# A change to a kernel

A Trainium2 kernel in raw Bass. Each change is traced through the code before it is run; then its result is given, and at the end why.

## The inputs

From the reference program:

~~~python
D_MODEL = 2048
BATCH = 1
SEQ = 512
DEPTH = 1
MLSTM_HEADS = 4
MLSTM_HEAD_DIM = 256
D_MLSTM = MLSTM_HEADS * MLSTM_HEAD_DIM
CHUNK = 128
FOURIER_GROUPS = 4
FOURIER_GROUP_DIM = 256
D_FOURIER = FOURIER_GROUPS * FOURIER_GROUP_DIM
N_BRANCHES = 2
N_EXPERTS = 16
CAPACITY_FACTOR = 2
D_EXPERT = 1024
EPS = 1e-6
N_GATE_COLS = 4 * MLSTM_HEADS
N_IN = 4 * D_MLSTM + D_FOURIER + N_GATE_COLS + N_BRANCHES * D_MODEL
kernel_name = "hybrid_mlstm_fnet_ec_moe_encoder"
_drawn_inputs = setup_inputs
def setup_inputs(seed: int = 0) -> dict:
    key = jax.random.key(seed)
    ks = jax.random.split(key, 16)
    f32 = jnp.float32
    nrm = lambda k, shape, fan_in: jax.random.normal(k, shape, f32) * (fan_in ** -0.5)
    x = jax.random.normal(ks[0], (BATCH, SEQ, D_MODEL), f32)
    norm1_g = 1.0 + 0.02 * jax.random.normal(ks[1], (DEPTH, D_MODEL), f32)
    w_in = nrm(ks[2], (DEPTH, D_MODEL, N_IN), D_MODEL)
    b_i = 0.1 * jax.random.normal(ks[3], (DEPTH, 2, MLSTM_HEADS), f32)
    b_f = 3.0 + 3.0 * jax.random.uniform(ks[4], (DEPTH, 2, MLSTM_HEADS), f32)
    b_if = jnp.stack([b_i[:, 0], b_f[:, 0], b_i[:, 1], b_f[:, 1]], axis=1)
    mh_g = 1.0 + 0.02 * jax.random.normal(ks[5], (DEPTH, D_MLSTM), f32)
    w_a = nrm(ks[6], (DEPTH, D_MLSTM, D_MODEL), D_MLSTM)
    w_b = nrm(ks[7], (DEPTH, D_FOURIER, D_MODEL), D_FOURIER)
    w_out = nrm(ks[8], (DEPTH, D_MODEL, D_MODEL), D_MODEL)
    norm2_g = 1.0 + 0.02 * jax.random.normal(ks[9], (DEPTH, D_MODEL), f32)
    w_router = nrm(ks[10], (DEPTH, D_MODEL, N_EXPERTS), D_MODEL)
    w1 = nrm(ks[11], (DEPTH, N_EXPERTS, D_MODEL, D_EXPERT), D_MODEL)
    w3 = nrm(ks[12], (DEPTH, N_EXPERTS, D_MODEL, D_EXPERT), D_MODEL)
    w2 = nrm(ks[13], (DEPTH, N_EXPERTS, D_EXPERT, D_MODEL), D_EXPERT)
    final_g = 1.0 + 0.02 * jax.random.normal(ks[14], (D_MODEL,), f32)
    return {"x": x, "norm1_g": norm1_g, "w_in": w_in, "b_if": b_if, "mh_g": mh_g,
            "w_a": w_a, "w_b": w_b, "w_out": w_out, "norm2_g": norm2_g,
            "w_router": w_router, "w1": w1, "w3": w3, "w2": w2, "final_g": final_g}
def setup_inputs(seed=0):
    import zlib
    import numpy as np
    out = dict(_drawn_inputs(seed))
    spreads = {}
    factors = {'mh_g': 7.095, 'norm2_g': 4.323, 'final_g': 2.786}
    for name, (base, spread) in spreads.items():
        noise = np.random.default_rng([zlib.crc32(name.encode()), seed]).standard_normal(out[name].shape)
        drawn = base * np.exp(spread * noise) if base else spread * noise
        out[name] = __import__('jax').numpy.asarray(drawn.astype(out[name].dtype))
    for name, factor in factors.items():
        out[name] = (out[name] * factor).astype(out[name].dtype)
    return out
~~~

## The kernel

This version passes the check below. Parts that the changes do not touch are left out, as marked.

~~~python
from contextlib import ExitStack
import numpy as np
import concourse.bass as bass
from concourse import mybir
ACT = mybir.ActivationFunctionType
ALU = mybir.AluOpType
F32 = mybir.dt.float32
F32R = mybir.dt.float32r
BF16 = mybir.dt.bfloat16
AXX = mybir.AxisListType.X
ds = bass.ds
P = 128
SEQ, D = 512, 2048
NT, KD = SEQ // P, D // P
H, DH = 4, 256
DM = H * DH
KM = DM // P
N_GATE = 4 * H
E, CAP, FE = 16, 64, 1024
KF = FE // P
EPS = 1e-6
NB = 512
COL_Q, COL_K, COL_V, COL_O, COL_U = (DM * i for i in range(5))
COL_IF = 5 * DM
COL_GA = COL_IF + N_GATE
COL_GB = COL_GA + D
MASKED = -1e30
DENSE_RING, DENSE_AHEAD = 4, 3
C_ID, C_IOTA, C_PAIR, C_SELI, C_SELF, C_MASK, C_SELROW = 0, 128, 256, 320, 384, 448, 1472
C_END = C_SELROW + 8 * P
def shape_constants():
# ... lines 32 to 34 left out
    c[:, C_IOTA:C_IOTA + P] = np.arange(P) % CAP
    c[p, C_PAIR + p % CAP] = 1.0
    for h in range(H):
        for direction in range(2):
# ... lines 39 to 43 left out
    c[:, C_MASK:C_MASK + NB] = np.tile(later, (1, NT))
    c[:, C_MASK + NB:C_MASK + 2 * NB] = np.tile(later.T, (1, NT))
# ... lines 46 to 50 left out
def build(nc, x, norm1_g, w_in, b_if, mh_g, w_a, w_b, w_out, norm2_g, w_router, w1, w3, w2, final_g,
# ... lines 52 to 54 left out
    KB = 1024
    BASE = 16512
    def sb(name, kb, shape, dt=F32):
        return nc.alloc_sbuf_tensor_at(name, shape, dt, offset=BASE + int(kb * KB))
    def sem(name):
        return ctx.enter_context(nc.semaphore(name))
# ... lines 61 to 86 left out
    wgt = sb("wgt", 154.5, [P, 2, 2, NB])
    neg_m = sb("neg_m", 204, [64, NB])
    diag = sb("diag", 164.5, [P, 2, NB])
    a_col = sb("a_col", 9.75, [P, NT, 64])
    em_col = sb("em_col", 206, [P, NT, 64])
    sel_pair = sb("sel_pair", 162.5, [64, 4, P])
    r_g16 = sb("r_g16", 140.5, [N_GATE, NB])
    r_ones = sb("r_ones", 142.5, [64, NB])
    r_1 = sb("r_1", 144.5, [64, NB])
    r_2 = sb("r_2", 146.5, [64, NB])
    r_b = sb("r_b", 148.5, [64, NB])
    r_m = sb("r_m", 150.5, [64, NB])
    r_a = sb("r_a", 152.5, [64, NB])
    hm = sb("hm", 188, [P, KM, NB])
    merged = sb("merged", 108, [P, KD, NB])
    bh = sb("bh", 140, [P, KM, NB], F32R)
    bl = sb("bl", 156, [P, KM, NB], F32R)
    sig = sb("sig", 172, [P, 4, NB])
    x2 = sb("x2", 140, [P, NT, D])
    x2t = sb("x2t", 108, [P, KD, NB])
    gain = sb("gain", 76, [P, D])
    h2 = sb("h2", 12, [P, NT, D])
    logit = sb("logit", 5.75, [P, NT, E])
    work = sb("work", 88, [E, NB])
    picked = sb("picked", 90, [E, NB])
    place = sb("place", 86, [E, NB])
    e_ones = sb("e_ones", 3.75, [E, NB])
    top8 = sb("top8", 84, [E, 8])
    h2_parts = sb("h2_parts", 108, [P, NT, 2, D], BF16)
    h2_rest = sb("h2_rest", 92, [P, NT, D], BF16)
    aff = sb("aff", 204, [P, NT, E + 1])
    slot = sb("slot", 204.5, [P, NT, E + 1])
    gate = sb("gate", 205, [P, 1])
    stat = sb("stat", 205.25, [P, 48])
    ring_at = (172, 180, 188, 196, 28, 36)
    eraw = [sb(f"eraw{s}", kb, [P, D]) for s, kb in enumerate(ring_at)]
    elo = [sb(f"elo{s}", kb, [P, D], F32R) for s, kb in enumerate(ring_at)]
    ehi = sb("ehi", 44, [P, 3, D], F32R)
    act_s = sb("act_s", 68, [P, NB])
    onehot = sb("onehot", 70, [P, NT, P])
    onehot_b = sb("onehot_b", 72, [P, NT, CAP], BF16)
    h_f = sb("h_f", 73, [P, NB])
    xg = sb("xg", 76, [P, KD, P], F32R)
    ab = sb("ab", 84, [P, FE])
    hx = sb("hx", 88, [P, KF, P], F32R)
    onehot_t = sb("onehot_t", 1.75, [P, NB], F32R)
    scattered = sb("scattered", 5.75, [P, 2, NB])
    yh = sb("yh", 12, [P, D], F32R)
    yl = sb("yl", 20, [P, D], F32R)
    fgain = sb("fgain", 44, [P, D])
    junk_g = sb("junk_g", 60, [P, D])
    ps = ctx.enter_context(nc.psum_tensor("ps", [P, 8, NB], F32))
    ident = cst[:, C_ID:C_ID + P]
    iota = cst[:, C_IOTA:C_IOTA + P]
    pair_sum = cst[:, C_PAIR:C_PAIR + CAP]
    g1_col = small[:, 0:16]
    g2_col = small[:, 64:80]
    ss2_parts = small[:, 80:96]
    mh_col = small[:, 16:24]
    bif_col = small[0:N_GATE, 24:25]
    ss1 = small[:, 28:32]
    rs1 = small[:, 32:36]
    neg_half = small[:, 36:40]
    den = small[:, 40:48]
    ssh = small[:, 48:52]
# ... lines 152 to 155 left out
    def row_chunk(w, k, col, g):
        width = (w.shape[1] - col) // NB * NB
        block = w[k * P:(k + 2) * P, col:col + width].rearrange("(k p) (g n) -> p g k n", p=P, n=NB)
        return block[:, ds(g, 1)].rearrange("p g k n -> p (g k) n")
    A_N, C_N, D_N, E_N = 12, 32, 12, 16
    A_IT, C_IT, D_IT, E_IT = 2, 2, 4, 2
# ... lines 162 to 166 left out
    DENSE = E0 + E_N * E_IT
# ... lines 168 to 170 left out
    raw_in = [sem(f"raw_in{s}") for s in range(4)]
    hi_ready, lo_ready, chunk_used = sem("hi_ready"), sem("lo_ready"), sem("chunk_used")
    neg_half_set = sem("neg_half_set")
    ss1_ready, rs1_mid, rs1_ready = sem("ss1_ready"), sem("rs1_mid"), sem("rs1_ready")
# ... lines 175 to 196 left out
    x2t_mm, x2t_act, x2t_dve = sem("x2t_mm"), sem("x2t_act"), sem("x2t_dve")
    logit_mm, logit_added = sem("logit_mm"), sem("logit_added")
    sq2_ready, ss2_ready, rs2_mid, rs2_ready, h2_ready = (sem("sq2_ready"), sem("ss2_ready"), sem("rs2_mid"),
                                                          sem("rs2_ready"), sem("h2_ready"))
    part1_ready, rem1_ready, part2_ready, rest_ready = (sem("part1_ready"), sem("rem1_ready"), sem("part2_ready"),
                                                        sem("rest_ready"))
    rest_p_ready = sem("rest_p_ready")
    logit_scaled, negmax_ready, expl_ready, aff_ready = (sem("logit_scaled"), sem("negmax_ready"),
                                                         sem("expl_ready"), sem("aff_ready"))
    aff_t_mm, f_chain, slot_mm, slot_ready = sem("aff_t_mm"), sem("f_chain"), sem("slot_mm"), sem("slot_ready")
# ... lines 207 to 209 left out
    onehot_ready, gather_mm, xgh_ready, xgl_ready = (sem("onehot_ready"), sem("gather_mm"), sem("xgh_ready"),
                                                     sem("xgl_ready"))
    gate_g_mm, gate_ready, onehot_t_mm, onehot_t_ready = (sem("gate_g_mm"), sem("gate_ready"),
                                                          sem("onehot_t_mm"), sem("onehot_t_ready"))
    a_out, at_mm, a_tanh, silu_ready = sem("a_out"), sem("at_mm"), sem("a_tanh"), sem("silu_ready")
    b_out, bt_mm, h_ready, hh_ready, hl_ready = (sem("b_out"), sem("bt_mm"),
                                                              sem("h_ready"), sem("hh_ready"), sem("hl_ready"))
    yh_ready, yl_ready, sc_out_mm, acc_ready = (sem("yh_ready"), sem("yl_ready"),
                                                      sem("sc_out_mm"), sem("acc_ready"))
    fg_in, ss3_ready, rs3_mid, rs3_ready, fin_ready, out_written = (sem("fg_in"), sem("ss3_ready"), sem("rs3_mid"),
# ... lines 220 to 222 left out
    E_CH = 24
    RING, E_HI = len(eraw), 3
    @block.sync
    def _(sp):
        def load(n0, per, i, j, src, slots=1):
            n = n0 + j
            if n >= 4 and slots:
                sp.wait_ge(chunk_used, i * per + (n - 4 + slots))
            sp.dma_start(raw[:, n % 4], src).then_inc(raw_in[n % 4], 16)
        sp.dma_start(cst[:, 0:C_MASK], consts[:, 0:C_MASK]).then_inc(ident_in, 16)
        sp.wait_ge(x_in[1], 16)
        for j in range(4):
            load(A0, 0, 0, j, row_chunk(w_in, 2 * j, COL_U, 0))
        sp.dma_start(cst[:, C_MASK:C_END], consts[:, C_MASK:C_END]).then_inc(tables_in, 16)
        for i in range(A_IT):
            for j in range(4 if i == 0 else 0, 8):
                load(A0 + i * A_N, 0, 0, j, row_chunk(w_in, 2 * j, COL_U, i))
            for t in range(NT):
                load(A0 + i * A_N, 0, 0, 8 + t,
                     dft_token[t * P:(t + 1) * P, :].rearrange("p (k n) -> p k n", k=2))
        with sp.Fori(1, C_IT + 1) as turn:
            i = turn - 1
            for g, col in enumerate((COL_K, COL_Q, COL_V, COL_O)):
# ... lines 246 to 248 left out
        for base, col, w in ((D0, COL_GB, w_b), (D2, COL_GA, w_a)):
            with sp.Fori(1, D_IT + 1) as turn:
                i = turn - 1
                for j in range(8):
                    load(base, D_N, i, j, row_chunk(w_in, 2 * j, col, i), slots=2 if j == 7 else 1)
                for j in range(4):
                    load(base, D_N, i, 8 + j, row_chunk(w, 2 * j, 0, i), slots=0 if j == 0 else 1)
        with sp.Fori(1, E_IT + 1) as turn:
            i = turn - 1
            for g in range(2):
                for j in range(8):
                    load(E0, E_N, i, 8 * g + j, row_chunk(w_out, 2 * j, 0, i * 2 + g))
        def load_expert(n, c, used=True):
            if used:
                sp.wait_ge(echunk_used, n * E_CH + (c - RING + 1))
            if c < 16:
                w = w1 if c < 8 else w3
                k = 2 * (c % 8)
                src = w[ds(n, 1), k * P:(k + 2) * P, :].rearrange("e (k p) n -> p (e k) n", p=P)
                dst = eraw[c % RING].rearrange("p (k n) -> p k n", k=2)
            else:
                k = c - 16
                src = w2[ds(n, 1), k * P:(k + 1) * P, :].rearrange("e p n -> p (e n)")
                dst = eraw[c % RING][:]
            sp.dma_start(dst, src).then_inc(eraw_in[c % RING], 16)
        for c in range(E_CH):
            if c == 0:
                sp.wait_ge(merged_ready, 2 * D_IT)
            if c == 4:
                sp.wait_ge(rest_p_ready, 2)
            load_expert(0, c, used=c >= RING)
        with sp.Fori(2, E + 1) as turn:
            for c in range(E_CH):
                load_expert(turn - 1, c)
        for t in range(NT):
            sp.wait_ge(fin_ready, t + 1)
            sp.dma_start(out[t * P:(t + 1) * P, :], x2[:, t]).then_inc(out_written, 16)
        sp.wait_ge(out_written, 16 * NT)
    @block.scalar
    def _(act):
        copy = ACT.Copy
        def split_hi(n0, per, i, j):
            n = n0 + j
            act.wait_ge(raw_in[n % DENSE_RING], i * (per // DENSE_RING * 16) + 16 * (n // DENSE_RING + 1))
            if n >= DENSE_RING:
                act.wait_ge(chunk_used, i * per + (n - DENSE_RING + 1))
            act.activation(hi[:, n % DENSE_RING], raw[:, n % DENSE_RING], copy).then_inc(hi_ready, 1)
        for t in range(NT):
            act.dma_start(xin[:, t], x[t * P:(t + 1) * P, :]).then_inc(x_in[t], 16)
        act.dma_start(g1_col, norm1_g.rearrange("o (k p) -> p (o k)", p=P)).then_inc(vectors_in, 16)
        act.dma_start(g2_col, norm2_g.rearrange("o (k p) -> p (o k)", p=P)).then_inc(vectors_in, 16)
# ... lines 300 to 309 left out
        for k in range(KD):
            act.wait_ge(xt_mm, k + 1)
            act.activation(xh[:, k], ps[:, k % 8], copy, scale=g1_col[:, k:k + 1]).then_inc(xh_ready, 1)
            if k >= KD - DENSE_AHEAD - 1 and k < KD - 1:
                split_hi(A0, 0, 0, k - (KD - DENSE_AHEAD - 1))
        act.wait_ge(dft_in, 16)
        act.wait_ge(ss1_ready, NT)
        act.activation(dft_hi[:], dft_raw[:], copy).then_inc(dft_hi_ready, 1)
        act.activation(wif_h[:], wif[:], copy).then_inc(wif_hi_ready, 1)
        for i in range(A_IT):
            for j in range(A_N):
# ... lines 321 to 331 left out
                if i == 1 and j == 6:
                    act.wait_ge(rows_t, 1)
                    act.activation(a_col[:], ps[:, 7, 0:256].rearrange("p (t c) -> p t c", t=NT),
                                   copy).then_inc(cols_ready, 1)
                    act.activation(em_col[:], ps[:, 7, 256:512].rearrange("p (t c) -> p t c", t=NT), ACT.Exp,
                                   scale=-1.0).then_inc(cols_ready, 1)
                if j == 7:
                    act.wait_ge(chunk_used, A0 + i * A_N + 8)
                    for m in range(4):
                        act.activation(uh[:, m], ps[:, m], copy).then_inc(uh_ready, 1)
                    for b in range(8):
                        act.wait_ge(v_mm, 8 * i + b + 1)
                        act.activation(vh[:, b % 4, b // 4], ps[:, (4 + b) % 8], copy).then_inc(vh_ready, 1)
                if j == 11:
                    act.wait_ge(chunk_used, A0 + (i + 1) * A_N)
                    for m in range(2):
                        act.activation(uf[:, 4 * i + m], ps[:, 4 + m], copy).then_inc(uf_act, 1)
        def decay_weights(i, hh, ss):
            act.wait_ge(diag_ready, i * 4 + (2 * hh + 2))
# ... lines 351 to 363 left out
        def head_squares(i, hh, ts):
            for t in ts:
                act.wait_ge(pv_out, i * 8 + (4 * hh + t + 1))
                if t or hh:
                    act.wait_ge(ssh_ready, i * 8 + (4 * hh + t))
                act.activation(junk_h[:], hcomb[:, t], ACT.Square, scale=DH ** -0.5,
                               accum_out=ssh[:, t:t + 1]).then_inc(ssh_ready, 1)
        with act.Fori(0, C_IT) as i:
            for j in range(C_N):
                split_hi(C0, C_N, i, j + DENSE_AHEAD)
                if j == 7:
                    act.wait_ge(chunk_used, i * C_N + (C0 + 8))
                    for m in range(2):
                        act.activation(k_t[:, m], ps[:, 4 + m], copy).then_inc(kq_act, 1)
                if j == 15:
                    act.wait_ge(chunk_used, i * C_N + (C0 + 16))
                    for m in range(2):
                        act.activation(q_t[:, m], ps[:, m], copy).then_inc(kq_act, 1)
                if j in (17, 18):
                    decay_weights(i, 0, (0, 1) if j == 17 else (2, 3))
                if j == 23:
                    act.wait_ge(chunk_used, i * C_N + (C0 + 24))
                    for t in range(2):
                        act.activation(v_aug[:, t, :, 0:DH], ps[:, 4 + t].rearrange("p (h d) -> p h d", h=2),
                                       copy).then_inc(v_act, 1)
                if j in (24, 25):
                    head_squares(i, 0, (0, 1) if j == 24 else (2, 3))
# ... lines 391 to 394 left out
                if j == 31:
                    act.wait_ge(chunk_used, i * C_N + (C0 + 32))
                    for m in range(4):
                        act.activation(o_t[:, m], ps[:, 4 + m], ACT.Tanh, scale=0.5).then_inc(o_tanh, 1)
        for half, base in ((0, D0), (1, D2)):
            src = hm if half else uf
            if half:
                act.wait_ge(chunk_used, D2)
            else:
                act.wait_ge(mh_scaled, 1)
                act.wait_ge(hm_ready, 4 * C_IT)
                act.wait_ge(hn_t, 2 * C_IT)
            for k in range(KM):
                act.activation(bh[:, k], src[:, k], copy,
                               scale=mh_col[:, k:k + 1] if half else 0.5).then_inc(bh_ready, 1)
            if not half:
                act.wait_ge(bl_ready, KM)
            def gated_group(i, merge_from=None):
                for j in range(D_N):
                    split_hi(base, D_N, i, j + DENSE_AHEAD)
                    if j == 7:
                        act.wait_ge(chunk_used, i * D_N + (base + 8))
                        if half or not isinstance(i, int):
                            act.wait_ge(merged_ready, i + D_IT * half)
                        for m in range(4):
                            act.activation(sig[:, m], ps[:, m], ACT.Tanh, scale=0.5).then_inc(sig_tanh, 1)
                    if j >= 8 and merge_from is not None:
                        for k in range(3 * (j - 8), 3 * (j - 7)):
                            act.activation(xh[:, k], merged[:, k], copy).then_inc(mh_ready, 1)
            if half == 0:
                gated_group(0)
# ... lines 426 to 432 left out
        for k in range(12, KD):
            act.activation(xh[:, k], merged[:, k], copy).then_inc(mh_ready, 1)
        act.wait_ge(chunk_used, E0)
        for t in range(NT):
            act.dma_start(x2[:, t], x[t * P:(t + 1) * P, :]).then_inc(x2_in, 16)
        act.dma_start(wif[:], w_router.rearrange("(k p) n -> p k n", p=P)).then_inc(wr_in, 16)
        def squares(g):
            act.wait_ge(x2_ready, 4 * g + 4)
            for t in range(NT):
                n = 4 * g + t
                if n:
                    act.wait_ge(sq2_ready, n)
                act.activation(junk_f[:], x2[:, t, g * NB:(g + 1) * NB], ACT.Square,
                               accum_out=ss2_parts[:, n:n + 1]).then_inc(sq2_ready, 1)
        def transposed_act(g):
            for c in range(2):
                act.wait_ge(x2t_mm, 4 * g + c + 1)
                act.activation(x2t[:, 4 * g + c], ps[:, 4 * (g % 2) + c], copy).then_inc(x2t_act, 1)
        for g in range(4):
            for j in range(8):
                if 8 * g + j < 4 * 8 - DENSE_AHEAD:
                    split_hi(E0, 0, 0, 8 * g + j + DENSE_AHEAD)
                if g and j == 1:
                    squares(g - 1)
                if g and j == 3:
                    transposed_act(g - 1)
        act.wait_ge(chunk_used, DENSE)
        act.dma_start(gain[:], norm2_g[0:1, :].partition_broadcast(P)).then_inc(gain_in, 16)
        squares(3)
        transposed_act(3)
        for t in range(2):
            act.wait_ge(h2_ready, t + 1)
            if t == 0:
                act.wait_ge(logit_mm, 4)
            act.activation(h2_parts[:, t, 0], h2[:, t], copy).then_inc(part1_ready, 1)
        for t in range(NT):
            act.wait_ge(negmax_ready, 1)
            act.activation(logit[:, t], logit[:, t], ACT.Exp, bias=stat[:, 8 + t:9 + t],
                           accum_out=stat[:, 12 + t:13 + t]).then_inc(expl_ready, 1)
        for t in range(2, NT):
            act.wait_ge(h2_ready, t + 1)
            act.activation(h2_parts[:, t, 0], h2[:, t], copy).then_inc(part1_ready, 1)
        for t in range(NT):
            act.wait_ge(rem1_ready, t + 1)
            act.activation(h2_parts[:, t, 1], h2[:, t], copy).then_inc(part2_ready, 1)
        def split_ehi(n, c, first=False):
            act.wait_ge(eraw_in[c % RING], n * (E_CH // RING * 16) + 16 * (c // RING + 1))
            if not first:
                act.wait_ge(echunk_used, n * E_CH + (c - E_HI + 1))
            act.activation(ehi[:, c % E_HI], eraw[c % RING][:], copy).then_inc(ehi_ready, 1)
        def gathered_hi(n, half):
            act.wait_ge(gather_mm, 2 * n + (half + 1))
            act.activation(xg[:, 8 * half:8 * half + 8, 0:CAP], ps[:, half].rearrange("p (k n) -> p k n", k=8),
                           copy).then_inc(xgh_ready, 1)
        def onehot_bf16(n):
            act.wait_ge(onehot_ready, n + 1)
            act.activation(onehot_b[:], onehot[:, :, 0:CAP], copy).then_inc(onehot_b_ready, 1)
        act.wait_ge(logit_mm, 4)
        for c in range(E_HI):
            split_ehi(0, c, True)
        onehot_bf16(0)
        gathered_hi(0, 0)
        gathered_hi(0, 1)
        def expert(n, last):
            for c in range(E_CH):
                if c and not (last and c > E_CH - E_HI):
                    split_ehi(n, c + E_HI - 1)
                if 2 <= c <= 9:
                    for blk in (2 * c - 4, 2 * c - 3):
                        act.wait_ge(sc_out_mm, n * 16 + (blk + 1))
                        act.wait_ge(acc_ready, n * 16 + (blk - 1 + 2))
                        act.activation(scattered[:, blk % 2], ps[:, 4 + blk % 4], copy).then_inc(scat_out, 1)
                if c == 15:
                    act.wait_ge(echunk_used, n * E_CH + 16)
                    for b in range(2):
                        act.activation(ab[:, b * NB:(b + 1) * NB], ps[:, 2 + b], copy).then_inc(b_out, 1)
                    onehot_bf16(n + 1)
                    act.wait_ge(h_ready, n + 1)
                    act.activation(hx[:, :, 0:CAP], h_f[:].rearrange("p (k n) -> p k n", k=KF),
                                   copy).then_inc(hh_ready, 1)
                if c == 7:
                    act.wait_ge(echunk_used, n * E_CH + 8)
                    for b in range(2):
                        act.activation(ab[:, b * NB:(b + 1) * NB], ps[:, b], copy).then_inc(a_out, 1)
                if c == 9:
                    act.wait_ge(at_mm, n + 1)
                    act.activation(act_s[:], ps[:, 0], ACT.Tanh, scale=0.5).then_inc(a_tanh, 1)
                if c == 13:
                    act.wait_ge(onehot_t_mm, n + 1)
                    act.activation(onehot_t[:], ps[:, 1], copy).then_inc(onehot_t_ready, 1)
                if c == 19:
                    gathered_hi(n + 1, 0)
                if c == 22:
                    gathered_hi(n + 1, 1)
                if c == 23:
                    act.wait_ge(echunk_used, n * E_CH + E_CH)
                    act.wait_ge(gate_ready, n + 1)
                    for b in range(4):
                        act.activation(yh[:, b * NB:(b + 1) * NB], ps[:, 4 + b], copy,
                                       scale=gate[:, 0:1]).then_inc(yh_ready, 1)
        with act.Fori(0, E - 1) as n:
            expert(n, False)
# ... lines 535 to 544 left out
    def _(pool):
        pool.memset(neg_half, -0.5).then_inc(neg_half_set, 1)
        pool.memset(eps4, EPS).then_inc(neg_half_set, 1)
        for t in range(NT):
            pool.wait_ge(ss1_ready, t + 1)
            if t == 0:
                pool.wait_ge(neg_half_set, 2)
            pool.tensor_scalar(rs1[:, t:t + 1], ss1[:, t:t + 1], 1.0 / D, EPS, ALU.mult, ALU.add).then_inc(rs1_mid, 1)
            pool.wait_ge(rs1_mid, t + 1)
            pool.tensor_tensor(rs1[:, t:t + 1], rs1[:, t:t + 1], neg_half[:, 0:1], ALU.pow).then_inc(rs1_ready, 1)
        pool.wait_ge(dft_lo_ready, 1)
        pool.wait_ge(ul_ready, 4 * A_IT)
        pool.wait_ge(chunk_used, C0)
        pool.memset(v_aug[:, :, :, DH:DH + 1], 1.0).then_inc(ones_ready, 1)
        with pool.Fori(0, C_IT) as i:
            for hh in range(2):
                pool.wait_ge(ssh_ready, i * 8 + 4 * hh + 4)
                pool.tensor_tensor(rsh, ssh, eps4, ALU.add).then_inc(rsh_mid, 1)
                pool.wait_ge(rsh_mid, i * 2 + (hh + 1))
                pool.tensor_tensor(rsh, rsh, neg_half, ALU.pow).then_inc(rsh_ready, 1)
        pool.wait_ge(ss2_ready, 1)
        pool.tensor_scalar(stat[:, 4:8], stat[:, 0:4], 1.0 / D, EPS, ALU.mult, ALU.add).then_inc(rs2_mid, 1)
        pool.wait_ge(rs2_mid, 1)
        pool.tensor_tensor(stat[:, 4:8], stat[:, 4:8], neg_half, ALU.pow).then_inc(rs2_ready, 1)
        for t in range(NT):
            pool.wait_ge(part1_ready, t + 1)
            pool.tensor_tensor(h2[:, t], h2[:, t], h2_parts[:, t, 0], ALU.subtract).then_inc(rem1_ready, 1)
        for t in range(2, NT):
            pool.wait_ge(part2_ready, t + 1)
            pool.tensor_tensor(h2_rest[:, t], h2[:, t], h2_parts[:, t, 1], ALU.subtract).then_inc(rest_p_ready, 1)
        pool.wait_ge(rest_ready, 2)
        pool.memset(yh[:].bitcast(F32), 0.0).then_inc(yh_ready, 4)
        pool.memset(yl[:].bitcast(F32), 0.0).then_inc(yl_ready, 4)
        pool.wait_ge(aff_t_mm, 1)
        pool.memset(onehot_t[:].bitcast(F32), 0.0).then_inc(onehot_t_ready, 1)
        pool.wait_ge(x2_ready, 16)
        pool.sem_inc(acc_ready, 2)
        with pool.Fori(0, E) as n:
            for blk in range(16):
                t, b = blk // 4, blk % 4
                pool.wait_ge(scat_out, n * 16 + (blk + 1))
                dst = x2[:, t, b * NB:(b + 1) * NB]
                pool.tensor_tensor(dst, dst, scattered[:, blk % 2], ALU.add).then_inc(acc_ready, 1)
        for t in range(NT):
            pool.wait_ge(ss3_ready, t + 1)
            pool.tensor_scalar(stat[:, 4 + t:5 + t], stat[:, t:t + 1], 1.0 / D, EPS, ALU.mult,
                               ALU.add).then_inc(rs3_mid, 1)
            pool.wait_ge(rs3_mid, t + 1)
            pool.tensor_tensor(stat[:, 4 + t:5 + t], stat[:, 4 + t:5 + t], neg_half[:, 0:1],
                               ALU.pow).then_inc(rs3_ready, 1)
    @block.vector
    def _(dve):
        def split_lo(n0, per, i, j):
            n = n0 + j
            dve.wait_ge(hi_ready, i * per + (n + 1))
            at = n % DENSE_RING
            dve.tensor_tensor(lo[:, at], raw[:, at], hi[:, at].bitcast(F32),
                              ALU.subtract).then_inc(lo_ready, 1)
# ... lines 603 to 637 left out
        for i in range(A_IT):
            for j in range(A_N):
# ... lines 640 to 651 left out
                if j == 11:
                    dve.wait_ge(chunk_used, A0 + (i + 1) * A_N)
                    for m in range(2, 4):
                        dve.tensor_copy(uf[:, 4 * i + m], ps[:, 4 + m]).then_inc(uf_dve, 1)
        dve.wait_ge(tables_in, 16)
        def mask_diagonal(i, hh):
            for d in range(2):
                dve.wait_ge(bc_mm, i * 4 + (2 * hh + d + 1))
                dve.tensor_tensor(diag[:, d], ps[:, d], cst[:, C_MASK + d * NB:C_MASK + (d + 1) * NB],
                                  ALU.add).then_inc(diag_ready, 1)
# ... lines 662 to 696 left out
        def head_norm(i, hh):
            dve.wait_ge(rsh_ready, i * 2 + (hh + 1))
            for t in range(NT):
                dve.tensor_scalar(hcomb[:, t], hcomb[:, t], rsh[:, t:t + 1], None, ALU.mult).then_inc(hn_ready, 1)
            dve.wait_ge(hn_t, i * 2 + (hh + 1))
            for c in range(2):
                dve.tensor_copy(hm[:, ds(i * 4 + (2 * hh + c), 1)].rearrange("p a b -> p (a b)"),
                                ps[:, c]).then_inc(hm_out, 1)
        with dve.Fori(0, C_IT) as i:
            for j in range(C_N):
                split_lo(C0, C_N, i, j + DENSE_AHEAD)
                if j == 7:
                    dve.wait_ge(chunk_used, i * C_N + (C0 + 8))
                    for m in range(2, 4):
                        dve.tensor_copy(k_t[:, m], ps[:, 4 + m]).then_inc(kq_dve, 1)
                    dve.tensor_copy(sel_pair[:].rearrange("p a b -> p (a b)"),
                                    cst[0:64, ds(i * 4 * P + C_SELROW, 4 * P)]).then_inc(sel_ready, 1)
                if j == 15:
                    dve.wait_ge(chunk_used, i * C_N + (C0 + 16))
                    for m in range(2, 4):
                        dve.tensor_copy(q_t[:, m], ps[:, m]).then_inc(kq_dve, 1)
# ... lines 718 to 720 left out
                if j == 23:
                    dve.wait_ge(chunk_used, i * C_N + (C0 + 24))
                    for t in range(2, 4):
                        dve.tensor_copy(v_aug[:, t, :, 0:DH],
# ... lines 725 to 744 left out
        def merged_lo(ks):
            for k in ks:
                dve.wait_ge(mh_ready, k + 1)
                dve.tensor_tensor(xl[:, k], merged[:, k], xh[:, k].bitcast(F32), ALU.subtract).then_inc(ml_ready, 1)
        for half, base in ((0, D0), (1, D2)):
# ... lines 750 to 755 left out
            def merge_group(i, merge_from=None):
                for j in range(D_N):
# ... lines 758 to 760 left out
                    if j == 11:
                        dve.wait_ge(chunk_used, i * D_N + (base + D_N))
                        for m in range(4):
                            dve.wait_ge(sig_tanh, i * 4 + (4 * D_IT * half + m + 1))
# ... lines 765 to 781 left out
        def add_out(g):
            dve.wait_ge(chunk_used, E0 + 8 * (g + 1))
            if g == 0:
                dve.wait_ge(x2_in, 16 * NT)
            for t in range(NT):
                dst = x2[:, t, g * NB:(g + 1) * NB]
                dve.tensor_tensor(dst, dst, ps[:, 4 * (g % 2) + t], ALU.add).then_inc(x2_ready, 1)
        def transposed_dve(g):
            for c in range(2, 4):
                dve.wait_ge(x2t_mm, 4 * g + c + 1)
                dve.tensor_copy(x2t[:, 4 * g + c], ps[:, 4 * (g % 2) + c]).then_inc(x2t_dve, 1)
        def add_logits(g):
            dve.wait_ge(logit_mm, g + 1)
            part = ps[:, 4 * (g % 2), 0:NT * E].rearrange("p (t e) -> p t e", t=NT)
            if g == 0:
                dve.tensor_copy(logit[:], part).then_inc(logit_added, 1)
            else:
                dve.wait_ge(logit_added, g)
                dve.tensor_tensor(logit[:], logit[:], part, ALU.add).then_inc(logit_added, 1)
# ... lines 801 to 813 left out
                    add_out(g)
        dve.memset(aff[:], 0.0).then_inc(f_chain, 1)
        dve.memset(slot[:], -1.0).then_inc(f_chain, 1)
        dve.wait_ge(sq2_ready, 16)
        dve.memset(e_ones[:], 1.0).then_inc(f_chain, 1)
        dve.tensor_reduce(stat[:, 0:4], ss2_parts.rearrange("p (g t) -> p t g", g=4), AXX,
                          ALU.add).then_inc(ss2_ready, 1)
        transposed_dve(3)
        def normed(t):
            dve.scalar_tensor_tensor(h2[:, t], x2[:, t], stat[:, 4 + t:5 + t], gain[:], ALU.mult,
                                     ALU.mult).then_inc(h2_ready, 1)
        dve.wait_ge(rs2_ready, 1)
        dve.wait_ge(gain_in, 16)
        normed(0)
        normed(1)
        add_logits(3)
        dve.wait_ge(logit_added, 4)
        dve.tensor_tensor(logit[:], logit[:], stat[:, 4:8].unsqueeze(2).to_broadcast([P, NT, E]),
                          ALU.mult).then_inc(logit_scaled, 1)
        dve.wait_ge(logit_scaled, 1)
        dve.tensor_reduce(stat[:, 8:12], logit[:], AXX, ALU.max, negate=True).then_inc(negmax_ready, 1)
        normed(2)
        dve.wait_ge(expl_ready, NT)
        dve.reciprocal(stat[:, 16:20], stat[:, 12:16]).then_inc(f_chain, 1)
        dve.wait_ge(f_chain, 4)
        for t in range(NT):
            dve.tensor_scalar(aff[:, t, 0:E], logit[:, t], stat[:, 16 + t:17 + t], None,
                              ALU.mult).then_inc(aff_ready, 1)
        dve.wait_ge(aff_t_mm, 1)
        dve.tensor_copy(work[:], ps[0:E, 5]).then_inc(f_chain, 1)
        normed(3)
        n = 5
        for r in range(CAP // 8):
            dve.wait_ge(f_chain, n)
            dve.max(top8[:], work[:]).then_inc(f_chain, 1)
            dve.wait_ge(f_chain, n + 1)
            dve.match_replace(work[:], top8[:], work[:], -1.0).then_inc(f_chain, 1)
            n += 2
        dve.wait_ge(f_chain, n)
        dve.tensor_scalar(picked[:], work[:], 0.0, None, ALU.is_lt).then_inc(f_chain, 1)
        dve.wait_ge(f_chain, n + 1)
        dve.tensor_tensor_scan(place[:], e_ones[:], picked[:], 0.0, ALU.mult, ALU.add).then_inc(f_chain, 1)
        dve.wait_ge(f_chain, n + 2)
        dve.tensor_tensor(place[:], place[:], picked[:], ALU.mult).then_inc(f_chain, 1)
        dve.wait_ge(f_chain, n + 3)
        dve.tensor_scalar(place[:], place[:], 1.0, None, ALU.subtract).then_inc(f_chain, 1)
        def rest(t):
            dve.wait_ge(part2_ready, t + 1)
            dve.tensor_tensor(h2_rest[:, t], h2[:, t], h2_parts[:, t, 1], ALU.subtract).then_inc(rest_ready, 1)
        rest(0)
        dve.wait_ge(slot_mm, 1)
        dve.tensor_copy(slot[:, :, 0:E], ps[:, 6, 0:NT * E].rearrange("p (t e) -> p t e", t=NT)).then_inc(slot_ready, 1)
        def split_elo(n, c):
            dve.wait_ge(ehi_ready, n * E_CH + (c + 1))
            dve.tensor_tensor(elo[c % RING][:], eraw[c % RING][:], ehi[:, c % E_HI].bitcast(F32),
                              ALU.subtract).then_inc(elo_ready, 1)
        def gathered_lo(n, half):
            dve.wait_ge(xgh_ready, 2 * n + (half + 1))
            dve.tensor_tensor(xg[:, 8 * half:8 * half + 8, CAP:2 * CAP],
                              ps[:, half].rearrange("p (k n) -> p k n", k=8),
                              xg[:, 8 * half:8 * half + 8, 0:CAP].bitcast(F32),
                              ALU.subtract).then_inc(xgl_ready, 1)
        def build_onehot(n):
            dve.tensor_tensor(onehot[:], cst[:, C_IOTA:C_IOTA + P].unsqueeze(1).to_broadcast([P, NT, P]),
                              slot[:, :, ds(n, 1)].to_broadcast([P, NT, P]), ALU.is_equal).then_inc(onehot_ready, 1)
        def gate_out(n):
            dve.wait_ge(gate_g_mm, n + 1)
            dve.tensor_copy(gate[:], ps[:, 2, 0:1]).then_inc(gate_ready, 1)
        dve.wait_ge(slot_ready, 1)
        build_onehot(0)
        rest(1)
        for c in range(E_HI):
            split_elo(0, c)
        gathered_lo(0, 0)
        gathered_lo(0, 1)
        gate_out(0)
        def expert(n, last):
            for c in range(E_CH):
                if c and not (last and c > E_CH - E_HI):
                    split_elo(n, c + E_HI - 1)
                if c == 10:
                    dve.wait_ge(a_tanh, n + 1)
                    dve.scalar_tensor_tensor(act_s[:], act_s[:], 1.0, ps[:, 0], ALU.add,
                                             ALU.mult).then_inc(silu_ready, 1)
                if c == 14:
                    dve.wait_ge(onehot_t_mm, n + 1)
                    build_onehot(n + 1)
                if c == 15:
                    dve.wait_ge(bt_mm, n + 1)
                    dve.wait_ge(silu_ready, n + 1)
                    dve.scalar_tensor_tensor(h_f[:], ps[:, 2], 0.5, act_s[:], ALU.mult,
                                             ALU.mult).then_inc(h_ready, 1)
                    dve.wait_ge(hh_ready, n + 1)
                    dve.tensor_tensor(hx[:, :, CAP:2 * CAP], h_f[:].rearrange("p (k n) -> p k n", k=KF),
                                      hx[:, :, 0:CAP].bitcast(F32), ALU.subtract).then_inc(hl_ready, 1)
                if c == 19:
                    gathered_lo(n + 1, 0)
                if c == 22:
                    gathered_lo(n + 1, 1)
                if c == 23:
                    for b in range(4):
                        dve.wait_ge(yh_ready, n * 4 + (b + 5))
                        dve.scalar_tensor_tensor(yl[:, b * NB:(b + 1) * NB], ps[:, 4 + b], gate[:, 0:1],
                                                 yh[:, b * NB:(b + 1) * NB].bitcast(F32), ALU.mult,
                                                 ALU.subtract).then_inc(yl_ready, 1)
                    dve.wait_ge(yl_ready, n * 4 + 8)
                    gate_out(n + 1)
        with dve.Fori(0, E - 1) as n:
# ... lines 922 to 924 left out
        def final_norm(t):
            dve.wait_ge(fg_in, 16)
            dve.wait_ge(rs3_ready, t + 1)
            dve.scalar_tensor_tensor(x2[:, t], x2[:, t], stat[:, 4 + t:5 + t], fgain[:], ALU.mult,
                                     ALU.mult).then_inc(fin_ready, 1)
# ... lines 930 to 940 left out
    def _(pe):
        def three(dst, wh, wl, mh, ml, first, last):
            pe.matmul(dst, wh, mh, start=first, stop=False)
            pe.matmul(dst, wh, ml, start=False, stop=False)
            return pe.matmul(dst, wl, mh, start=False, stop=last)
        def weights_stationary(n0, per, i, j, mh, ml, bank0, k0, k_total, done=None):
            n = n0 + j
            pe.wait_ge(lo_ready, i * per + (n + 1))
            for kk in range(2):
                k = k0 + kk
                for m in range(4):
                    cols = slice(m * P, (m + 1) * P)
                    ins = three(ps[:, bank0 + m], hi[:, n % DENSE_RING, kk, cols], lo[:, n % DENSE_RING, kk, cols],
                                mh[:, k], ml[:, k], k == 0, k == k_total - 1)
            ins.then_inc(chunk_used, 1)
        def tokens_stationary(n0, per, i, j, bank0, k0, k_total):
            n = n0 + j
            pe.wait_ge(lo_ready, i * per + (n + 1))
            for kk in range(2):
                k = k0 + kk
                for t in range(NT):
                    tok = slice(t * P, (t + 1) * P)
                    ins = three(ps[:, bank0 + t], xh[:, k, tok], xl[:, k, tok], hi[:, n % DENSE_RING, kk], lo[:, n % DENSE_RING, kk],
                                k == 0, k == k_total - 1)
            ins.then_inc(chunk_used, 1)
        pe.wait_ge(ident_in, 16)
        for t in range(NT):
# ... lines 968 to 978 left out
        for i in range(A_IT):
# ... lines 980 to 1020 left out
            for t in range(NT):
                n = base + 8 + t
                pe.wait_ge(lo_ready, n + 1)
                for m in range(4):
                    for cs in range(2):
                        c0 = cs * DH + (m % 2) * P
                        ins = three(ps[:, 4 + m], vh[:, t, m // 2, c0:c0 + P], vl[:, t, m // 2, c0:c0 + P],
                                    hi[:, n % DENSE_RING, cs], lo[:, n % DENSE_RING, cs], t == 0 and cs == 0, t == NT - 1 and cs == 1)
                ins.then_inc(chunk_used, 1)
        def decay_rows(i, hh):
            for d in range(2):
                pe.matmul(ps[:, d], sel_pair[:, 2 * hh + d], neg_m[:], start=True, stop=True).then_inc(bc_mm, 1)
        def scores(i, hh, ss):
            for s in ss:
                if s >= 2:
                    pe.wait_ge(p_ready, i * 16 + (8 * hh + 2 * s - 2))
                elif hh:
                    pe.wait_ge(pv_out, i * 8 + 4)
                for c in range(2):
                    ins = pe.matmul(ps[:, 2 + s % 2], k_t[:, 2 * hh + c, s * P:(s + 1) * P],
                                    q_t[:, 2 * hh + c], start=c == 0, stop=c == 1)
                ins.then_inc(sc_mm, 1)
# ... lines 1043 to 1055 left out
        def head_transpose(i, hh):
            pe.wait_ge(hn_ready, i * 8 + (4 * hh + 4))
            for t in range(NT):
                for c in range(2):
                    ins = pe.transpose(ps[:, c, t * P:(t + 1) * P], hcomb[:, t, c * P:(c + 1) * P], ident)
            ins.then_inc(hn_t, 1)
# ... lines 1062 to 1101 left out
            def gated_group(i, first):
                for j in range(8):
                    weights_stationary(base, D_N, i, j, xh, xl, 0, 2 * j, KD)
                pe.wait_ge(bl_ready, KM * (half + 1))
                if not first:
                    pe.wait_ge(merged_ready, i + D_IT * half)
                for j in range(4):
                    weights_stationary(base, D_N, i, 8 + j, bh, bl, 4, 2 * j, KM)
                pe.wait_ge(sig_tanh, i * 4 + (4 * D_IT * half + 4))
# ... lines 1111 to 1114 left out
        def transpose_x2(g):
            pe.wait_ge(x2_ready, 4 * g + 4)
            for c in range(4):
                for t in range(NT):
                    at = (4 * g + c) * P
                    ins = pe.transpose(ps[:, 4 * (g % 2) + c, t * P:(t + 1) * P], x2[:, t, at:at + P], ident)
                ins.then_inc(x2t_mm, 1)
        def logits(g):
            pe.wait_ge(x2t_act, 2 * g + 2)
            pe.wait_ge(x2t_dve, 2 * g + 2)
            if g == 0:
                pe.wait_ge(wg_ready, 1)
            for t in range(NT):
                for c in range(4):
                    k = 4 * g + c
                    ins = pe.matmul(ps[:, 4 * (g % 2), t * E:(t + 1) * E], x2t[:, k, t * P:(t + 1) * P], wif[:, k],
                                    start=c == 0, stop=c == 3)
            ins.then_inc(logit_mm, 1)
        for g in range(4):
            if g == 1:
# ... lines 1135 to 1148 left out
        for t in range(NT):
            ins = pe.transpose(ps[0:E, 5, t * P:(t + 1) * P], aff[:, t, 0:E], ident)
        ins.then_inc(aff_t_mm, 1)
        pe.wait_ge(f_chain, 5 + 2 * (CAP // 8) + 4)
        for t in range(NT):
            ins = pe.transpose(ps[:, 6, t * E:(t + 1) * E], place[:, t * P:(t + 1) * P], ident[0:E, 0:E])
        ins.then_inc(slot_mm, 1)
        def gather(ks, done):
            for k in ks:
                dst, cols = ps[:, k // 8, (k % 8) * CAP:(k % 8 + 1) * CAP], slice(k * P, (k + 1) * P)
                for t in range(NT):
                    pe.matmul(dst, h2_parts[:, t, 0, cols], onehot_b[:, t], start=t == 0, stop=False)
                    pe.matmul(dst, h2_parts[:, t, 1, cols], onehot_b[:, t], start=False, stop=False)
                    ins = pe.matmul(dst, h2_rest[:, t, cols], onehot_b[:, t], start=False, stop=t == NT - 1)
            if done:
                ins.then_inc(gather_mm, 1)
        def gather_gate(g):
            for t in range(NT):
                ins = pe.matmul(ps[:, 2, 0:1], onehot[:, t], aff[:, t, ds(g, 1)], start=t == 0, stop=t == NT - 1)
            ins.then_inc(gate_g_mm, 1)
        def scatter(blk):
            t, b = blk // 4, blk % 4
            tok, cols = slice(t * P, (t + 1) * P), slice(b * NB, (b + 1) * NB)
            pe.matmul(ps[:, 4 + b], onehot_t[:, tok], yh[:, cols], start=True, stop=False)
            pe.matmul(ps[:, 4 + b], onehot_t[:, tok], yl[:, cols], start=False, stop=True).then_inc(sc_out_mm, 1)
        pe.wait_ge(onehot_b_ready, 1)
        pe.wait_ge(rest_ready, 2)
        pe.wait_ge(rest_p_ready, 2)
        gather(range(0, 8), True)
        gather(range(8, 16), True)
        gather_gate(0)
        with pe.Fori(0, E) as n:
            pe.wait_ge(xgl_ready, n * 2 + 2)
            for c in range(E_CH):
# ... lines 1183 to 1204 left out
                if 1 <= c <= 8:
                    if c == 1:
                        pe.wait_ge(yl_ready, n * 4 + 4)
                        pe.wait_ge(onehot_t_ready, n + 1)
                    for blk in (2 * c - 2, 2 * c - 1):
                        if blk >= 4:
# ... lines 1211 to 1235 left out
                if c == 22:
                    gather_gate(n + 1)
        pe.wait_ge(yl_ready, 4 * E + 4)
        pe.wait_ge(onehot_t_ready, E + 1)
        for blk in range(16):
            pe.wait_ge(acc_ready, 16 * E + 2 + max(blk - 3, 0))
            scatter(blk)
_INS = ["x", "norm1_g", "w_in", "b_if", "mh_g", "w_a", "w_b", "w_out", "norm2_g", "w_router", "w1", "w3", "w2",
        "final_g"]
def kernel(**inputs):
    import concourse.bacc as bacc
    from concourse.bass_utils import run_bass_kernel_spmd
    nc = bacc.Bacc("TRN2", target_bir_lowering=False, num_devices=1)
    arrays = {f"in_{n}": np.ascontiguousarray(inputs[n]) for n in _INS}
    arrays["in_consts"], arrays["in_dft_channel"], arrays["in_dft_token"] = shape_constants()
    views = {n: nc.dram_tensor(n, a.shape, mybir.dt.from_np(a.dtype), kind="ExternalInput").ap()
             for n, a in arrays.items()}
    out = nc.dram_tensor("out", (1, SEQ, D), F32, kind="ExternalOutput").ap()
    make(nc, views, out)
    return run_bass_kernel_spmd(nc, [arrays], core_ids=[0]).results[0]["out"]
def make(nc, v, out):
    build(nc, v["in_x"].rearrange("b s d -> (b s) d"), v["in_norm1_g"],
          v["in_w_in"].rearrange("l d n -> (l d) n"), v["in_b_if"], v["in_mh_g"],
          v["in_w_a"].rearrange("l d n -> (l d) n"), v["in_w_b"].rearrange("l d n -> (l d) n"),
          v["in_w_out"].rearrange("l d n -> (l d) n"), v["in_norm2_g"],
          v["in_w_router"].rearrange("l d n -> (l d) n"),
          v["in_w1"].rearrange("l e d n -> (l e) d n"), v["in_w3"].rearrange("l e d n -> (l e) d n"),
          v["in_w2"].rearrange("l e d n -> (l e) d n"), v["in_final_g"], v["in_consts"], v["in_dft_channel"],
          v["in_dft_token"], out.rearrange("b s d -> (b s) d"))
~~~

## The check

Each version is built for the chip and then run in the instruction-level simulator with its race detector on. The run must end, and the outputs must be finite and agree with the reference within bounds. A version can fail by a data race, a semaphore race, a deadlock, NaN or inf, wrong values, a read of memory that it has not written, or a refusal by the build. The simulator fills memory that was never written with NaN and refuses most reads of bytes that still belong to an earlier tile.

## Change 1, to the kernel above

~~~diff
--- before.py
+++ after.py
@@ -105,7 +105,7 @@
     x2 = sb("x2", 140, [P, NT, D])
     x2t = sb("x2t", 108, [P, KD, NB])
     gain = sb("gain", 76, [P, D])
-    h2 = sb("h2", 12, [P, NT, D])
+    h2 = sb("h2", 44, [P, NT, D])
     logit = sb("logit", 5.75, [P, NT, E])
     work = sb("work", 88, [E, NB])
     picked = sb("picked", 90, [E, NB])
@@ -275,7 +275,7 @@
             if c == 0:
                 sp.wait_ge(merged_ready, 2 * D_IT)
             if c == 4:
-                sp.wait_ge(rest_p_ready, 2)
+                sp.wait_ge(chunk_used, DENSE)
             load_expert(0, c, used=c >= RING)
         with sp.Fori(2, E + 1) as turn:
             for c in range(E_CH):
@@ -460,16 +460,12 @@
         act.dma_start(gain[:], norm2_g[0:1, :].partition_broadcast(P)).then_inc(gain_in, 16)
         squares(3)
         transposed_act(3)
-        for t in range(2):
-            act.wait_ge(h2_ready, t + 1)
-            if t == 0:
-                act.wait_ge(logit_mm, 4)
-            act.activation(h2_parts[:, t, 0], h2[:, t], copy).then_inc(part1_ready, 1)
         for t in range(NT):
             act.wait_ge(negmax_ready, 1)
             act.activation(logit[:, t], logit[:, t], ACT.Exp, bias=stat[:, 8 + t:9 + t],
                            accum_out=stat[:, 12 + t:13 + t]).then_inc(expl_ready, 1)
-        for t in range(2, NT):
+        act.wait_ge(logit_mm, 4)
+        for t in range(NT):
             act.wait_ge(h2_ready, t + 1)
             act.activation(h2_parts[:, t, 0], h2[:, t], copy).then_inc(part1_ready, 1)
         for t in range(NT):
@@ -487,7 +483,8 @@
         def onehot_bf16(n):
             act.wait_ge(onehot_ready, n + 1)
             act.activation(onehot_b[:], onehot[:, :, 0:CAP], copy).then_inc(onehot_b_ready, 1)
-        act.wait_ge(logit_mm, 4)
+        act.wait_ge(rest_ready, 2)
+        act.wait_ge(rest_p_ready, 2)
         for c in range(E_HI):
             split_ehi(0, c, True)
         onehot_bf16(0)
@@ -566,17 +563,16 @@
         pool.tensor_scalar(stat[:, 4:8], stat[:, 0:4], 1.0 / D, EPS, ALU.mult, ALU.add).then_inc(rs2_mid, 1)
         pool.wait_ge(rs2_mid, 1)
         pool.tensor_tensor(stat[:, 4:8], stat[:, 4:8], neg_half, ALU.pow).then_inc(rs2_ready, 1)
+        pool.wait_ge(chunk_used, DENSE)
+        pool.memset(yh[:].bitcast(F32), 0.0).then_inc(yh_ready, 4)
+        pool.memset(yl[:].bitcast(F32), 0.0).then_inc(yl_ready, 4)
+        pool.memset(onehot_t[:].bitcast(F32), 0.0).then_inc(onehot_t_ready, 1)
         for t in range(NT):
             pool.wait_ge(part1_ready, t + 1)
             pool.tensor_tensor(h2[:, t], h2[:, t], h2_parts[:, t, 0], ALU.subtract).then_inc(rem1_ready, 1)
         for t in range(2, NT):
             pool.wait_ge(part2_ready, t + 1)
             pool.tensor_tensor(h2_rest[:, t], h2[:, t], h2_parts[:, t, 1], ALU.subtract).then_inc(rest_p_ready, 1)
-        pool.wait_ge(rest_ready, 2)
-        pool.memset(yh[:].bitcast(F32), 0.0).then_inc(yh_ready, 4)
-        pool.memset(yl[:].bitcast(F32), 0.0).then_inc(yl_ready, 4)
-        pool.wait_ge(aff_t_mm, 1)
-        pool.memset(onehot_t[:].bitcast(F32), 0.0).then_inc(onehot_t_ready, 1)
         pool.wait_ge(x2_ready, 16)
         pool.sem_inc(acc_ready, 2)
         with pool.Fori(0, E) as n:
@@ -832,13 +828,13 @@
                           ALU.mult).then_inc(logit_scaled, 1)
         dve.wait_ge(logit_scaled, 1)
         dve.tensor_reduce(stat[:, 8:12], logit[:], AXX, ALU.max, negate=True).then_inc(negmax_ready, 1)
-        normed(2)
         dve.wait_ge(expl_ready, NT)
         dve.reciprocal(stat[:, 16:20], stat[:, 12:16]).then_inc(f_chain, 1)
         dve.wait_ge(f_chain, 4)
         for t in range(NT):
             dve.tensor_scalar(aff[:, t, 0:E], logit[:, t], stat[:, 16 + t:17 + t], None,
                               ALU.mult).then_inc(aff_ready, 1)
+        normed(2)
         dve.wait_ge(aff_t_mm, 1)
         dve.tensor_copy(work[:], ps[0:E, 5]).then_inc(f_chain, 1)
         normed(3)
~~~

### Trace

1. The diff, hunk by hunk.
 - `h2` moves from 12 to 44 KiB, shape [P, 4, 2048] F32, 32 KiB.
 - sync, c == 4 of the first expert: `rest_p_ready >= 2` becomes `chunk_used >= DENSE`, gating `eraw[4]` (28 KiB) and later `eraw[5]` (36 KiB).
 - scalar: the four Exp activations now precede all four `h2_parts[:, t, 0]` copies. The `logit_mm` wait moves with the copies.
 - scalar: before `split_ehi(0, ...)`, `logit_mm` is replaced by `rest_ready >= 2` and `rest_p_ready >= 2`.
 - gpsimd: the memsets of `yh`, `yl`, `onehot_t` move ahead of the `h2` remainder work, behind `chunk_used >= DENSE`. The waits on `rest_ready` and `aff_t_mm` go.
 - vector: `normed(2)` moves from after `negmax_ready` to after the `aff` writes.

2. Byte map for the new `h2`. Each t takes 2048 * 4 = 8 KiB:
 - t=0: 44 to 52
 - t=1: 52 to 60
 - t=2: 60 to 68
 - t=3: 68 to 76

 Printed tensors inside 44 to 76 are:
 - `ehi` 44 to 68
 - `act_s` 68 to 70
 - `onehot` 70 to 72 (4*128*4 = 2 KiB)
 - `onehot_b` 72 to 72.5
 - `h_f` 73 to 75
 - `fgain` and `junk_g`, used at the end

 `gain` starts at 76, so it only touches. The old place, 12 to 44, held `yh`, `yl`, `eraw[4]` and `eraw[5]`. The questions are therefore who writes `ehi`, `onehot`, `onehot_b`, `act_s` and `h_f` first, and whether each such write follows the last use of `h2`.

3. First writes of `h2`. `normed(0)` waits `rs2_ready >= 1`, which follows `ss2_ready`, which follows `sq2_ready >= 16`, which follows `x2_ready` for g=3, which follows `chunk_used` at E0 + 32 = DENSE. All dense matmuls have thus completed, and `squares(3)` with its `junk_f` writes has too. The addresses of `xh`, `xl`, `hi`, `lo` are in lines left out, but all their dense readers are done. This start closes.

4. `eraw[4]` at 28 to 44, released at `chunk_used >= DENSE`. Old `h2` no longer lies there. Could `junk_f` or another left-out buffer still be used there while `squares(3)` runs? Its address is not printed, so no fault can be placed on it.

5. The gpsimd memsets. They follow the pool's `ss2_ready` wait and `rs2` work, so `sq2_ready` is already 16 and the dense phase is over. `yh` is 12 to 20 and `yl` 20 to 28, and neither meets new `h2`. `onehot_t` is 1.75 to 3.75. 448 columns * 4 bytes is 1.75 KiB, which suggests the mask part of `cst`. The masks' DVE readers come earlier on the vector queue than the `ss2_ready` reduce. The increments remain 4, 4 and 1, so `yh_ready`, `yl_ready` and `onehot_t_ready` keep their counts. GpSimd writes SBUF only. No fault shows here.

6. Deadlock from the reordered scalar block? The Exps wait `negmax_ready`. Its DVE producer needs `normed(0)`, `normed(1)`, `add_logits(3)` and `logit_scaled`, none of which needs a part-1 copy. `expl_ready` 4 releases the reciprocal and `aff`, then `normed(2)`. `aff_t_mm` comes from PE, and then `normed(3)` brings `h2_ready` to 4. The scalar copies t = 0 to 3 then go through. Pool's `rem1`, scalar's part 2 and pool's rest t = 2, 3 follow. `rest(0)` on DVE needs `part2_ready >= 1`, which is reachable, and `rest(1)` needs 2. Scalar's new wait on `rest_ready >= 2` needs `rest(1)`, whose DVE predecessors are `slot_ready` and `build_onehot(0)`. Neither needs scalar's later code. No cycle appears.

7. `ehi` against `h2`. `split_ehi(0, c)` for c = 0, 1, 2 writes 44 to 68 after `rest_ready >= 2` and `rest_p_ready >= 2`. Those cover `rest(0)` and `rest(1)` on DVE and t = 2, 3 on pool, the last readers of `h2`. Scalar's own part-2 reads feed those increments. This overlap is closed. `onehot_b` is written by scalar after the same waits, so it closes too. `act_s` and `h_f` come in the expert loop, later still.

8. `onehot` against `h2[:, 3]`. Bytes 70 to 72 lie inside 68 to 76. The writer is on the vector queue:
 `dve.wait_ge(slot_ready, 1)`
 `build_onehot(0)`
 `rest(1)`
 The new scalar waits do not guard DVE. What has DVE waited for by then?
 - `f_chain` values, its own increments.
 - `part2_ready >= 1`, from `rest(0)`.
 - `slot_mm >= 1`, from PE.
 - `slot_ready >= 1`, its own.

 The remaining uses of `h2[:, 3]` after `normed(3)` are:
 - scalar part 1, t=3, a read.
 - pool `rem1`, t=3: `pool.tensor_tensor(h2[:, t], h2[:, t], h2_parts[:, t, 0], ALU.subtract)`, a read and a write.
 - scalar part 2, t=3, a read.
 - pool rest, t=3: `pool.tensor_tensor(h2_rest[:, t], h2[:, t], h2_parts[:, t, 1], ...)`, a read, which raises `rest_p_ready` to 2.

9. Does `part2_ready >= 1` order any of these? The first part-2 activation is the t=0 one. It stands on scalar after all four part-1 copies, so the part-1 read of t=3 precedes it on that strict FIFO queue. It waits only for `rem1_ready >= 1`, meaning pool's t=0 subtract. Pool's t=3 subtract needs `rem1_ready` at 4, and part 2 for t=3 is the fourth increment of `part2_ready`. DVE asks for 1. Three uses remain outside this wait.

10. Does `slot_mm` order them? The printed PE code is `pe.wait_ge(f_chain, 5 + 2 * (CAP // 8) + 4)`, that is 25, then four transposes of `place`, then `slot_mm`. All of `f_chain` is raised by DVE: 3 memsets, the reciprocal and the `work` copy make 5, then 16 in the rounds, then 4, total 25. None passes through pool. PE waits `rest_ready` and `rest_p_ready` only before `gather`, after `slot_mm`. Could an unprinted PE line before the `aff` transposes wait for `rest_p_ready >= 2`? That would stand before `aff_t_mm`, which `normed(3)` needs, while `rest_p_ready` 2 needs `normed(3)`. It would hang, so it cannot supply the order.

11. Consequence on either side. If pool is late, its in-place subtract or rest reads `onehot` 0/1 values as t=3 columns 512 to 1023 (2 KiB offset / 4 = 512). It can also write subtracted data over `onehot`, which scalar then copies to `onehot_b`. Before the change `h2` ended at 44 and `onehot` at 70 was clear of it. Even if one timing happened to finish pool first, nothing orders the pair.

12. Remaining places. `normed(2)` moved later only delays `h2_ready` 3. `work`, `picked`, `place` and `top8` sit at 84 to 92, outside `h2`. `h2_rest` is 92 to 108 and `h2_parts` 108 to 140. `h2_parts` still follows `logit_mm >= 4`, so `x2t` is free. No further fault appears.

13. Weighing. The deciding fault is `build_onehot(0)` on DVE writing 70 to 72 KiB, with no order against pool's `rem1` and rest and scalar's part 2 of `h2[:, 3]`. It exists on every schedule as an unordered write/read and write/write pair. Wrong values would be its later effect. The forecast is that the race detector reports a data race on those bytes.

Verdict before the run: it fails with a data race (chance of passing: 4 in 100).

### Result

The version read memory that it had not written, or went out of bounds.

~~~text
RuntimeError: Attempt to read data for sbuf tensor h2_96 (id: 53) accessed memory that's potentially conflicting with
  - onehot_123 (line 58, 
~~~

## Trying a fix

Step 8 found this. The read is through `h2_96` (id 53). Line 58, the allocation in `sb`, belongs to `onehot_123`, and the message is cut there. DVE must wait for pool's `rest_p_ready` 2, which covers every late use of `h2[:, 3]`, before `build_onehot(0)`.

~~~diff
--- before.py
+++ after.py
@@ -877,4 +877,5 @@
             dve.tensor_copy(gate[:], ps[:, 2, 0:1]).then_inc(gate_ready, 1)
         dve.wait_ge(slot_ready, 1)
+        dve.wait_ge(rest_p_ready, 2)
         build_onehot(0)
         rest(1)
~~~

Pool's last `h2_rest` subtract follows all four `part2_ready` increments, so the new wait orders both pool's and scalar's uses of `h2[:, 3]` before `onehot`. It needs nothing from DVE after `normed(3)`, so no cycle forms, and no count changes. `rest(1)` reads 52 to 60 KiB, clear of `onehot`. The remaining risk is an unprinted buffer, such as `junk_f`, under the early ring loads or memsets. Chance of passing: 86 in 100.

The patched version passed the check.

The pass confirms that the new wait closes the fault in the simulator; the patched version was not run on a chip. It cures the fault and keeps the whole change. It gives up the overlap of `build_onehot(0)` with gpsimd's last subtracts, and also holds `rest(1)`, which does not need that wait. `rest(1)` could stand before the wait; that order was not tried. The pass shows no conflict from the unprinted buffers that the forecast named as a risk.

## Why change 1 failed

The rule that decides the case is that the first write of a new owner must be ordered after every remaining use of the old data in its bytes. `build_onehot(0)` had no such order after the last uses of `h2[:, 3]`, and the simulator refused a read of `h2` on bytes that conflict with `onehot`. Before the change `h2` ended at 44 KiB, so `onehot` at 70 needed no order against gpsimd's and scalar's last uses of `h2`.

The Trainium skill's overview says that engines run in parallel and synchronize only through semaphores.

On a chip, then, those reads could also take 0/1 values as `h2`, or gpsimd's in-place subtract could overwrite `onehot` data (not run).

The trace in hindsight. Steps 8 to 10 hold in what decides the case: `f_chain` 25, three uses of `h2[:, 3]` outside the wait, and the PE wait that could not stand earlier.

Step 13 went wrong: "The forecast is that the race detector reports a data race on those bytes." It assumed, without checking, that an unordered pair is reported as a race before anything else. The check as printed also says that the simulator refuses most reads of bytes that still belong to an earlier tile, and the message is a refused read of `h2` over `onehot`. Step 11 had already written the matching event: pool "reads `onehot` 0/1 values as t=3 columns 512 to 1023".

Comparing the work on both sides would have favoured that order. Gpsimd has four remainder subtracts and then two `h2_rest` subtracts of 2048 columns, in sequence. The vector engine has sixteen ops over 512 columns and a few more before `build_onehot(0)`. So `onehot` probably lands first, and the next t=3 read is refused. Step 13 set wrong values as the later effect and never weighed the refused read.

Two slips did not change the result. Step 9 says that gpsimd's t=3 subtract "needs `rem1_ready` at 4"; it waits for `part1_ready` 4 and itself raises `rem1_ready` to 4, which scalar's t=3 part 2 waits for. Step 4 puts `eraw[4]` at 28 to 44; it is 28 to 36, and `eraw[5]` is 36 to 44.

To carry over. When a buffer is moved over differently named tensors, list every remaining read and write of the old data, and see that the new owner's first write is ordered after all of them. If a late reader can come after that write, weigh the checker's refused read of another tile's bytes before forecasting a data race.
